# A change to a kernel

A Trainium2 kernel in raw Bass. Each change is traced through the code before it is run; then its result is given, and at the end why.

## The inputs

From the reference program:

~~~python
D_MODEL = 1024
BATCH = 1
SEQ = 512
DEPTH = 2
DEC_BATCH = 8
DEC_SEQ = 1
PAST_LEN = 1024
PAGE_SIZE = 128
N_MIXERS = 2
N_CONV_LAYERS = (DEPTH + 1) // 2
N_ATTN_LAYERS = DEPTH // 2
SC_WIDTH = 3
GROUPS = ((128, 1), (512, 4), (2048, 16))
N_GROUPS = len(GROUPS)
H_SLOT = 8
HEAD_DIM = 64
ATTN_WIDTH = H_SLOT * HEAD_DIM
QKV_WIDTH = N_GROUPS * 3 * ATTN_WIDTH
N_BUCKETS = 32
MAX_DISTANCE = 2048
QB = 128
D_FF = 2816
FFN_CONV_WIDTH = 3
EPS = 1e-6
SCALE = HEAD_DIM ** -0.5
NEG = -1e30
kernel_name = 'hybrid_shortconv_dilated_swa_convffn_step'
_drawn_inputs = setup_inputs
def setup_inputs(seed: int = 0) -> dict:
    key = jax.random.key(seed)
    ks = jax.random.split(key, 24)
    def nrm(k, shape, scale):
        return scale * jax.random.normal(k, shape, jnp.float32)
    buf = [min(win, PAST_LEN) for win, _ in GROUPS]
    return {
        'x_prompt': nrm(ks[0], (BATCH, SEQ, D_MODEL), 1.0),
        'x_sample': nrm(ks[1], (DEC_BATCH, DEC_SEQ, D_MODEL), 1.0),
        'state_sc_conv': nrm(ks[2], (N_CONV_LAYERS, DEC_BATCH, SC_WIDTH - 1, D_MODEL), 1.0),
        'cache_kv_d1': nrm(ks[3], (N_ATTN_LAYERS, DEC_BATCH, buf[0], 2, H_SLOT, HEAD_DIM), 1.0),
        'cache_kv_d4': nrm(ks[4], (N_ATTN_LAYERS, DEC_BATCH, buf[1], 2, H_SLOT, HEAD_DIM), 1.0),
        'cache_kv_d16': nrm(ks[5], (N_ATTN_LAYERS, DEC_BATCH, buf[2], 2, H_SLOT, HEAD_DIM), 1.0),
        'state_ffn_conv': nrm(ks[6], (DEPTH, DEC_BATCH, FFN_CONV_WIDTH - 1, D_FF), 1.0),
        'norm_mix': 1.0 + nrm(ks[7], (DEPTH, D_MODEL), 0.02),
        'norm_ffn': 1.0 + nrm(ks[8], (DEPTH, D_MODEL), 0.02),
        'sc_w_in': nrm(ks[9], (N_CONV_LAYERS, D_MODEL, 3 * D_MODEL), D_MODEL ** -0.5),
        'sc_conv_w': nrm(ks[10], (N_CONV_LAYERS, SC_WIDTH, D_MODEL), SC_WIDTH ** -0.5),
        'sc_w_out': nrm(ks[11], (N_CONV_LAYERS, D_MODEL, D_MODEL), D_MODEL ** -0.5),
        'attn_w_qkv': nrm(ks[12], (N_ATTN_LAYERS, D_MODEL, QKV_WIDTH), D_MODEL ** -0.5),
        'attn_q_norm': 1.0 + nrm(ks[13], (N_ATTN_LAYERS, HEAD_DIM), 0.02),
        'attn_k_norm': 1.0 + nrm(ks[14], (N_ATTN_LAYERS, HEAD_DIM), 0.02),
        'attn_w_out': nrm(ks[15], (N_ATTN_LAYERS, ATTN_WIDTH, D_MODEL), ATTN_WIDTH ** -0.5),
        'rel_bias': nrm(ks[16], (N_BUCKETS, N_GROUPS * H_SLOT), 0.5),
        'ffn_w_gate': nrm(ks[17], (DEPTH, D_MODEL, D_FF), D_MODEL ** -0.5),
        'ffn_w_up': nrm(ks[18], (DEPTH, D_MODEL, D_FF), D_MODEL ** -0.5),
        'ffn_conv_w': nrm(ks[19], (DEPTH, FFN_CONV_WIDTH, D_FF), FFN_CONV_WIDTH ** -0.5),
        'ffn_conv_b': nrm(ks[20], (DEPTH, D_FF), 0.02),
        'ffn_w_down': nrm(ks[21], (DEPTH, D_FF, D_MODEL), D_FF ** -0.5),
    }
def setup_inputs(seed=0):
    import zlib
    import numpy as np
    out = dict(_drawn_inputs(seed))
    spreads = {}
    factors = {'attn_q_norm': 8.0, 'attn_k_norm': 4.128, 'ffn_conv_b': 5.049}
    for name, (base, spread) in spreads.items():
        noise = np.random.default_rng([zlib.crc32(name.encode()), seed]).standard_normal(out[name].shape)
        drawn = base * np.exp(spread * noise) if base else spread * noise
        out[name] = __import__('jax').numpy.asarray(drawn.astype(out[name].dtype))
    for name, factor in factors.items():
        out[name] = (out[name] * factor).astype(out[name].dtype)
    return out
~~~

## The kernel

This version passes the check below. Parts that the changes do not touch are left out, as marked.

~~~python
import math
from contextlib import ExitStack
import numpy as np
import concourse.bass as bass
from concourse import mybir
F32 = mybir.dt.float32
F32R = mybir.dt.float32r
ALU = mybir.AluOpType
ACT = mybir.ActivationFunctionType
AX_X = mybir.AxisListType.X
P = 128
D = 1024
# ... lines 13 to 15 left out
HALF = 260
# ... lines 17 to 19 left out
FK = FF // P
H = 8
DH = 64
AW = H * DH
# ... lines 24 to 37 left out
SCALE = DH ** -0.5
# ... lines 39 to 90 left out
class Chain:
    def __init__(self, eng, sem):
        self.eng, self.sem, self.base = eng, sem, 0
        self.it, self.per, self.local = 0, 0, 0
    def begin(self, it=0, per=0):
        self.it, self.per, self.local = it, per, 0
# ... lines 97 to 100 left out
    def end(self, iters=1):
        assert iters == 1 or self.local == self.per, (self.local, self.per)
        self.base += self.local * iters
def build(nc, x_prompt, x_sample, state_sc, cache1, cache4, cache16, state_ffn, norm_mix, norm_ffn, sc_w_in,
# ... lines 105 to 111 left out
    new_rows = nc.dram_tensor("new_rows", (NP_, 3, NG, NS, P), F32, kind="Internal").ap()
    bias_tab = nc.dram_tensor("bias_tab", (H, P, TBW), F32, kind="Internal").ap()
    with ExitStack() as ctx:
        def sb(name, shape, dt=F32):
            return ctx.enter_context(nc.sbuf_tensor(name, shape, dt))
        def sem(name):
            return ctx.enter_context(nc.semaphore(name))
        x = sb("x", [P, DK, 2, HALF])
        with ExitStack() as same:
            hh = same.enter_context(nc.sbuf_tensor("hh", [P, DK, 2, HALF], F32R))
            hl = same.enter_context(nc.sbuf_tensor("hl", [P, DK, 2, HALF], F32R))
        held = sb("held", [P, 2 * DK * 2 * HALF])
        r = sb("r", [P, 2, HALF])
        ssq = sb("ssq", [P, 2, HALF])
        wraw = sb("wraw", [P, 4, DK, P])
        wh = [sb(f"wh{s}", [P, DK, P], F32R) for s in range(2)]
# ... lines 128 to 133 stand in the diff
        t1 = sb("t1", [P, 2, HALF])
        params = sb("params", [P, NPC])
        hist_sc = sb("hist_sc", [P, 16, DK])
        hist_ffn = sb("hist_ffn", [P, 2, 16, FK])
        newh = sb("newh", [P, 18 * FK])
# ... lines 139 to 145 stand in the diff
        with ExitStack() as same:
            yh_r = same.enter_context(nc.sbuf_tensor("yh", [P, FK, 2, HALF], F32R))[:]
# ... lines 148 to 153 stand in the diff
            o = pos[0]
# ... lines 155 to 161 stand in the diff
        qk_t = attn(2 * TT).rearrange("p (t n) -> p t n", t=2)
        inv = attn(TT).rearrange("p (h n) -> p h n", h=2)
        v_t = attn(SEQ)
        pt = [attn(4 * P) for _ in range(2)]
        pos[0] = (FK + NYT) * 2 * HALF
        v_tok = attn(2 * NG * SEQ).rearrange("p (u g t d) -> p u g t d", u=2, g=NG, t=4)
        k_blocks = attn(2 * NG * SEQ).rearrange("p (u g n) -> p u g n", u=2, g=NG)
        tb = attn(2 * 2 * T0W).rearrange("p (j n) -> p j n", j=2)
        lg = [attn(4 * P) for _ in range(2)]
        samp_out = attn(2 * P)
        o32 = t1
        skv = sb("skv", [P, 3, NS, P])
        samp = sb("samp", [P, 3 * NG, NS])
        row_q = sb("row_q", [NG * NS, P])
        row_kv = sb("row_kv", [2 * NG * NS, P])
        rb = sb("rb", [NB + 1, NG * H])
        key_bias = sb("key_bias", [P, NG, H])
        acc = ctx.enter_context(nc.psum_tensor("acc", [P, 2, 2, 512], F32))
        M = ctx.enter_context(nc.psum_tensor("M", [P, 2, 512], F32))
        N = ctx.enter_context(nc.psum_tensor("N", [P, 2, 512], F32))
# ... lines 182 to 200 left out
        pool_set = sem("pool_set")
# ... lines 202 to 210 left out
        ms_ready = sem("ms_ready")
        r_ready = sem("r_ready")
        u_ready = sem("u_ready")
        c0_ready = sem("c0_ready")
        rows_kept = sem("rows_kept")
        conv_done = sem("conv_done")
        silu_ready = sem("silu_ready")
        y_ready = sem("y_ready")
        yh_ready = sem("yh_ready")
        yl_ready = sem("yl_ready")
        rows_t = sem("rows_t")
        rows_tok = sem("rows_tok")
        vec_mm = sem("vec_mm")
        vec_sb = sem("vec_sb")
        vec_out = sem("vec_out")
        tab_out = sem("tab_out")
# ... lines 227 to 232 stand in the diff
        s_ready = sem("s_ready")
        neg_ready = sem("neg_ready")
        e_ready = sem("e_ready")
        inv_sum = sem("inv_sum")
        p_ready0 = sem("p_ready0")
        p_ready1 = sem("p_ready1")
        pt_ready = sem("pt_ready")
        pt_kept = sem("pt_kept")
        o_ready = sem("o_ready")
        o_kept = sem("o_kept")
        kv_ready = sem("kv_ready")
        kv_kept = sem("kv_kept")
        kv_out = sem("kv_out")
        k_kept = sem("k_kept")
        rowq_t = sem("rowq_t")
        rowq_kept = sem("rowq_kept")
# ... lines 249 to 286 left out
        stages, at = [], (0, 0, [0] * 4)
# ... lines 288 to 314 left out
        OUT = slice(2 * P, 3 * P)
        wo_h = yh_r[:, NYT:NYT + 2].rearrange("p f h n -> p (f h n)")[:, 0:DK * P].rearrange("p (m n) -> p m n", m=DK)
        wo_l = yl_r[:, NYT:NYT + 2].rearrange("p f h n -> p (f h n)")[:, 0:DK * P].rearrange("p (m n) -> p m n", m=DK)
# ... lines 318 to 332 left out
        def x_bank(m):
            return (M[:, 0], M[:, 1], N[:, 0], N[:, 1])[m % 4].rearrange("p (h n) -> p h n", h=2)
        def x_square(m):
            return (t1[:], sq)[m % 2] if m else ssq[:]
        def sample_rows(s, h2):
            return B0[s, 2 * P + h2:4 * P:QB + 2].rearrange("p (h n) -> p h n", h=2)
        def wo_bank(m):
            return (M, N, acc[:, 1], M, N, M, N, M)[m]
        WO_FREED = (None, None, None, 0, 1, 3, 4, 5)
        block = ctx.enter_context(nc.Block())
        @block.sync
        def _(sp):
# ... lines 345 to 353 left out
            for i in range(4):
                s = slice(i * D // 4, (i + 1) * D // 4)
# ... lines 356 to 373 left out
            for i in range(2):
                sp.dma_start(gq[i * DH:(i + 1) * DH, 0:1], q_norm.rearrange("o d -> d o")).then_inc(gains_in, 16)
                sp.dma_start(gq[i * DH:(i + 1) * DH, 1:2], k_norm.rearrange("o d -> d o")).then_inc(gains_in, 16)
# ... lines 377 to 438 left out
            def cache_rows(ps, g, kv, dst, done):
                src = caches[g][0].rearrange("b (n s) k h d -> n s b k (h d)", s=GROUPS[g][1])[:, 0, :, kv, :]
                sp.dma_start(dst[0:NBACK[g]], src[:, :, ps * P:(ps + 1) * P]).then_inc(done, 16)
            def fresh_rows(ps, kv, dst, done):
                sp.dma_start(dst[NBACK[2]:SK[2]], new_rows[ps, 1 + kv]).then_inc(done, 16)
            def query_rows(ps, g, dst, done):
                n = P if g < 2 else NBACK[2] + 1
                q = new_rows[ps, 0]
                sp.dma_start(dst[0:n].rearrange("p b d -> p (b d)"),
                             q[g:g + 1].rearrange("g b d -> g (b d)").partition_broadcast(n)
                             .rearrange("p o n -> p (o n)")).then_inc(done, 16)
                if g == 2:
                    sp.dma_start(dst[n:SK[2]], q[0:2]).then_inc(done, 16)
            def pair_rows_out(p):
                sp.wait_ge(kv_kept, 3 * p + 3)
                sp.wait_ge(k_kept, 3 * p + 3)
                cols = slice(p * P, (p + 1) * P)
# ... lines 456 to 458 left out
                for i in range(NCLS):
                    part, col = slice(i * QB, (i + 1) * QB), p * P + i * QB
# ... lines 461 to 463 left out
                for g in (1, 2):
# ... lines 465 to 467 left out
                    for i in range(NCLS):
                        part, col = slice(i * QB, (i + 1) * QB), p * P + i * QB
# ... lines 470 to 512 left out
            for cc in range(9 * NP_):
                p, c = divmod(cc, 9)
                if cc == 1:
                    sp.wait_ge(yl_ready, DK + FK)
                    for g in range(2):
                        s = slice(g * P, g * P + P)
# ... lines 519 to 571 left out
            sp.wait_ge(row_ready, 1)
            y = y_sample.rearrange("b s n -> (b s) n").rearrange("b (m i n) -> b m i n", m=DK, i=NCLS)
            for i in range(NCLS):
                sp.dma_start(y[:, 0:DK - 1, i, :], row_blocks[i * QB:i * QB + NS]).then_inc(out_done, 16)
            last = slice((DK - 1) * P, D)
            y = y_prompt[0].rearrange("(t p) n -> p t n", p=P)[:, :, last]
            sp.wait_ge(fin_tok_act, 1)
            sp.dma_start(y[:, 0:2], tok_last[:, 0:2]).then_inc(out_done, 16)
            sp.wait_ge(fin_tok, 1)
            sp.dma_start(y[:, 3], tok_last[:, 3]).then_inc(out_done, 16)
            sp.wait_ge(fin_rows, 1)
            sp.dma_start(y_sample.rearrange("(h b) s n -> b h (s n)", h=2)[:, :, last], rows_last) \
                .then_inc(out_done, 16)
            sp.wait_ge(kv_out, 16 * KV_LOADS * NP_)
            sp.wait_ge(out_done, OUT_ALL)
        @block.gpsimd
        def _(pool):
            pool.memset(ident[:], 0.0).then_inc(pool_set, 1)
            pool.memset(rms_ones[:], 1.0 / D).then_inc(pool_set, 1)
            pool.memset(head_ones[:], 1.0 / DH).then_inc(pool_set, 1)
# ... lines 592 to 597 stand in the diff
            plan = [(2, (KEEP[2] - 1) // 3, 3, 352), (1, KEEP[1] - 1, 1, 512), (0, KEEP[0] - 1, 1, 128)]
            with pool.Fori(0, NS) as b:
                n = 0
                for g, rows, pieces, desc in plan:
                    for i in range(pieces):
                        pool.wait_ge(chunk_used, b * 24 + (8 + 5 * n))
                        n += 1
                        lo = i * rows * row
                        pool.dma_start(
                            flat_out[g][bass.ds(b, 1), lo:lo + rows * row].rearrange("o (a c) -> (o a) c", a=desc),
                            flat_in[g][bass.ds(b, 1), lo + row:lo + row + rows * row]
                            .rearrange("o (a c) -> (o a) c", a=desc)).then_inc(copied, 16)
            pool.wait_ge(copied, 16 * NS * 5)
        GAIN = (PC_MIX, PC_FFN, PC_MIX + DK, PC_FFN + DK)
        def ahead(st, c):
            if not st.odd:
# ... lines 614 to 637 left out
        def _(act):
# ... lines 639 to 645 left out
            def split_hi(st, it, c):
                k = split_tiles(st, it, c)
                act.wait_ge(chunk_loaded[c % 4], st.loads(it, c))
                nc.scalar.activation(wh[c % 2][:, 0:k], wraw[:, c % 4, 0:k], ACT.Copy).then_inc(hi_done, 1)
# ... lines 650 to 656 left out
            def gained(norm, m, n):
# ... lines 658 to 661 left out
                nc.scalar.activation(hh[:, bass.ds(m, 1)], x[:, bass.ds(m, 1)], ACT.Copy,
# ... lines 663 to 665 left out
                nc.scalar.activation(sq, x[:, bass.ds(m, 1)].rearrange("p o h n -> p (o h) n"),
                                     ACT.Square).then_inc(sq_ready, 1)
# ... lines 668 to 671 left out
            def conv_act(v, f, hist, keep, nk, wcol, bcol):
                act.wait_ge(conv_done, v + 1)
                act.wait_ge(rows_kept, v + 1)
                ch.after(nc.scalar.activation(u_rows[:, :, 0:2],
                                              hist[:, :, bass.ds(f, 1)].rearrange("p (b w) o -> p b (w o)", w=2),
                                              ACT.Copy))
                act.wait_ge(u_ready, v + 1)
                if bcol is None:
                    nc.scalar.activation(cv[:], u[:, 0:CO], ACT.Copy,
# ... lines 681 to 685 left out
                nc.scalar.activation(k[:, 0:16].rearrange("p (b w) o -> p b (w o)", w=2), u_rows[:, :, 1:3], ACT.Copy)
                nc.scalar.activation(k[:, 16:18].rearrange("p w o -> p (w o)"), u[:, SEQ:SEQ + 2],
                                     ACT.Copy).then_inc(rows_kept, 1)
            def y_hi(n, slot):
                act.wait_ge(y_ready, n + 1)
                nc.scalar.activation(yh_r[:, bass.ds(slot, 1)].rearrange("p o h n -> p (o h) n"), y32[:],
                                     ACT.Copy).then_inc(yh_ready, 1)
            nc.scalar.preload_act_table_set("natural_log_exp_and_others")
            act.wait_ge(params_ready, 1)
            def x_high(m):
                act.wait_ge(xt_ready, m + 1)
                nc.scalar.activation(hh[:, m, :, 0:HP], x_bank(m), ACT.Copy,
                                     scale=params[:, PC_MIX + m:PC_MIX + m + 1]).then_inc(h_ready, 1)
            def x_copy(m):
                act.wait_ge(hl_ready, m + 1)
                nc.scalar.activation(x[:, m, :, 0:HP], x_bank(m), ACT.Copy).then_inc(x_odd, 1)
            x_high(0)
            act.wait_ge(chunk_loaded[0], 16)
            nc.scalar.activation(wh[0][:, 0:DK // 2], wraw[:, 0, 0:DK // 2], ACT.Copy).then_inc(hi_first, 1)
            x_high(1)
            nc.scalar.activation(wh[0][:, DK // 2:DK], wraw[:, 0, DK // 2:DK], ACT.Copy).then_inc(hi_done, 1)
# ... lines 707 to 717 left out
            for m in range(DK):
# ... lines 719 to 724 left out
                nc.scalar.activation(x_square(m), x[:, m], ACT.Square).then_inc(sq_ready, 1)
# ... lines 726 to 811 left out
                act.wait_ge(neg_ready, 2 * n + h2 + 1)
                nc.scalar.activation(lg[h2], lg[h2], ACT.Exp, bias=small[:, 8 * h2 + 1:8 * h2 + 2], scale=-1.0,
                                     accum_out=small[:, 8 * h2 + 2:8 * h2 + 3]).then_inc(e_ready, 1)
            def scale_unit(n):
                act.wait_ge(inv_sum, n + 1)
                nc.scalar.activation(lg[1], lg[1], ACT.Copy, scale=small[:, 11:12]).then_inc(p_ready1, 1)
            def pt_copy(n, bank, h2):
                act.wait_ge(pt_ready, 2 * n + h2 + 1)
                nc.scalar.activation(pt[h2], bank[:, h2, :], ACT.Copy).then_inc(pt_kept, 1)
            def pt_copies(n, bank):
                for h2 in range(2):
                    pt_copy(n, bank, h2)
            def head_rms(q):
                act.wait_ge(qms_ready, q + 1)
                if q:
                    act.wait_ge(norm_ready, q)
                ch.after(nc.scalar.activation(inv, N[:, :, 0:HALF], ACT.Ln, bias=small[:, 7:8]))
# ... lines 829 to 838 stand in the diff
                    act.wait_ge(kv_out, 16 * KV_LOADS * (p - 1))
                nc.scalar.activation(v_tok[:, p % 2, g], N[:, 1, :].rearrange("p (t d) -> p t d", t=4),
                                     ACT.Copy).then_inc(kv_kept, 1)
            def keep_queries(ps, bank):
                act.wait_ge(rowq_t, ps + 1)
                if ps:
                    act.wait_ge(rowq_out, 16 * ps)
                nc.scalar.activation(row_q[:], bank[0:NG * NS, 0:P], ACT.Copy).then_inc(rowq_kept, 1)
            def pair_y(pair):
                act.wait_ge(o_kept, pair * NCLS + NCLS)
                dst = yh_r[:, pair, :, 0:HP]
                nc.scalar.activation(dst, o32[:].rearrange("p h n -> p (h n)")[:, 0:SEQ]
                                     .rearrange("p (h n) -> p h n", h=2), ACT.Copy).then_inc(yh_ready, 1)
            def sample_exp(ps):
                act.wait_ge(samp_m, ps + 1)
                nc.scalar.activation(se, sl, ACT.Exp, bias=small[0:W, 4:5], scale=-1.0,
                                     accum_out=small[0:W, 5:6]).then_inc(samp_e, 1)
            def keep_values(ps):
                act.wait_ge(samp_v, ps + 1)
                nc.scalar.activation(samp_out, B0[:, 0:2 * P], ACT.Copy).then_inc(samp_o, 1)
            def sample_y(ps):
                act.wait_ge(samp_t, ps + 1)
                for h2 in range(2):
                    s = slice(h2 * DH, h2 * DH + DH)
                    last = nc.scalar.activation(yh_r[s, ps, :, HP:HALF], sample_rows(s, h2), ACT.Copy)
                last.then_inc(ys_hi, 1)
            for cc in range(9 * NP_):
                p, c = divmod(cc, 9)
# ... lines 867 to 872 stand in the diff
                    sample_exp(p - 1)
                if p and c and c % 2 == 0:
                    pt_copies(n, M)
                if c in ROWS and p >= ROWS[c][0]:
                    keep_kv(p - ROWS[c][0], ROWS[c][1])
                if p and c % 2:
                    exp_unit(n, 0)
                    exp_unit(n, 1)
# ... lines 881 to 888 stand in the diff
                if p and c == 8:
                    keep_values(p - 1)
            p, n0 = NP_ - 1, (NP_ - 1) * NCLS
            head_rms(6 * NP_ - 1)
            keep_queries(p, M[:, 0])
            step(S_QKV, 0, 9 * NP_ - 1)
            pair_y(p - 1)
            sample_y(p - 1)
            keep_kv(p, 2)
            for j in range(NCLS):
                exp_unit(n0 + j, 0)
                if j:
                    step(S_WO, 0, 2 * j - 1)
                exp_unit(n0 + j, 1)
                scale_unit(n0 + j)
                if j < NCLS - 1:
                    step(S_WO, 0, 2 * j)
                    pt_copies(n0 + j, N)
            sample_exp(p)
            pt_copies(n0 + 3, N)
            step(S_WO, 0, 6)
            act.wait_ge(wo3_in, 16)
            nc.scalar.activation(wo_h, wo_raw, ACT.Copy).then_inc(wo3_hi, 1)
# ... lines 912 to 916 left out
            def last_high(m):
                act.wait_ge(x_ready, m + (3 * DK + 1))
                nc.scalar.activation(hh[:, m], x[:, m], ACT.Copy,
                                     scale=params[:, GAIN[3] + m:GAIN[3] + m + 1]).then_inc(h_ready, 1)
            def last_square(m):
                if m >= 3:
                    act.wait_ge(ssq_ready, 3 * DK + m)
                nc.scalar.activation(x_square(m), x[:, m], ACT.Square).then_inc(sq_ready, 1)
# ... lines 925 to 939 left out
            def last_tokens(lo, hi, bank, n):
                act.wait_ge(fin_t, n)
                nc.scalar.activation(tok_last[:, lo:hi], bank[:, 0:(hi - lo) * P].rearrange("p (t n) -> p t n", n=P),
                                     ACT.Copy).then_inc(fin_tok_act, 1)
# ... lines 944 to 948 left out
        def _(dve):
            V = nc.vector
            ch = Chain(dve, dve_chain)
            def split_lo(st, it, c):
                dve.wait_ge(hi_done, st.chunk(it, c) + 1)
                k = split_tiles(st, it, c)
                V.tensor_tensor(wl[c % 2][:, 0:k], wraw[:, c % 4, 0:k], wh[c % 2][:, 0:k].bitcast(F32),
                                ALU.subtract).then_inc(split_done, 1)
# ... lines 957 to 961 left out
            def gained(norm, m, n, last=False):
# ... lines 963 to 965 left out
                V.scalar_tensor_tensor(out=hl[:, bass.ds(m, 1)].rearrange("p o h n -> p (o h) n"), in0=xm,
                                       scalar=params[:, bass.ds(m + GAIN[norm], 1)], in1=hm,
                                       op0=ALU.mult, op1=ALU.subtract).then_inc(hl_ready, 1)
                dve.wait_ge(sq_ready, n + 1)
                dve.wait_ge(ssq_ready, n + 1)
                V.tensor_tensor(ssq[:], ssq[:], sq, ALU.add).then_inc(ssq_ready, 1)
            def rms(norm):
                dve.wait_ge(ms_ready, 2 * norm + 1)
                V.tensor_scalar(r[:], N[:, :, 0:HALF], EPS, None, ALU.add).then_inc(ms_ready, 1)
# ... lines 975 to 989 left out
            def y_lo(n, slot):
                dve.wait_ge(yh_ready, n + 1)
                V.tensor_tensor(yl_r[:, bass.ds(slot, 1)].rearrange("p o h n -> p (o h) n"), y32[:],
                                yh[:, bass.ds(slot, 1)].rearrange("p o h n -> p (o h) n"),
                                ALU.subtract).then_inc(yl_ready, 1)
# ... lines 995 to 1004 left out
            V.tensor_copy(x[:, :, :, HP:HALF],
                          N[:, 1, 64:64 + DK * NS].rearrange("p (m h n) -> p m h n", m=DK, h=2)).then_inc(rows_split, 1)
# ... lines 1007 to 1009 left out
            V.tensor_tensor(gained_rows.rearrange("p m h n -> p m (h n)"),
                            N[:, 1, 64:64 + DK * NS].rearrange("p (m n) -> p m n", m=DK),
# ... lines 1012 to 1016 left out
            V.tensor_tensor(hl[:, :, :, HP:HALF], gained_rows, hh[:, :, :, HP:HALF].bitcast(F32),
                            ALU.subtract).then_inc(rows_split, 1)
            def x_low(m):
                dve.wait_ge(h_ready, m + 1)
                V.scalar_tensor_tensor(out=hl[:, m, :, 0:HP], in0=x_bank(m),
                                       scalar=params[:, PC_MIX + m:PC_MIX + m + 1],
                                       in1=hh[:, m, :, 0:HP].bitcast(F32), op0=ALU.mult,
                                       op1=ALU.subtract).then_inc(hl_ready, 1)
# ... lines 1025 to 1028 left out
            V.tensor_tensor(wl[0][:, 0:DK // 2], wraw[:, 0, 0:DK // 2], wh[0][:, 0:DK // 2].bitcast(F32),
                            ALU.subtract).then_inc(lo_first, 1)
# ... lines 1031 to 1033 left out
            V.tensor_tensor(wl[0][:, DK // 2:DK], wraw[:, 0, DK // 2:DK], wh[0][:, DK // 2:DK].bitcast(F32),
                            ALU.subtract).then_inc(split_done, 1)
# ... lines 1036 to 1059 left out
            for v in range(DK):
                it, j = v // 4, v % 4
                for c, dst in enumerate((bb[:], cc_[:], xx)):
# ... lines 1063 to 1068 left out
                    if v == 0 and c == 1:
                        dve.wait_ge(setup_t, 3)
                        V.tensor_copy(params[:, 7 * DK:NPC], N[:, 0, 0:8 * FK])
                        V.tensor_copy(params[:, 2 * DK:7 * DK], N[:, 0, 8 * FK + P:8 * FK + P + 5 * DK])
                        V.tensor_copy(hist_sc[:].rearrange("p x f -> p (x f)"), N[:, 0, 8 * FK:8 * FK + P])
                        V.tensor_copy(hist_ffn[:, 0].rearrange("p x f -> p (x f)"), N[:, 1, 0:16 * FK]) \
# ... lines 1075 to 1086 left out
                if v == 0:
                    dve.wait_ge(setup_t, 4)
                    V.tensor_copy(hist_ffn[:, 1].rearrange("p x f -> p (x f)"), N[:, 1, 0:16 * FK]) \
# ... lines 1090 to 1093 left out
            def rows_flush(n):
                dve.wait_ge(rows_t, n + 1)
                if n == 0:
                    V.tensor_copy(newh_tok[:, 0:P], N[:, 1, 0:P])
                    V.tensor_copy(newh_tok[0:16, P:2 * P], N[0:16, 1, P:2 * P]).then_inc(rows_tok, 1)
                else:
                    dve.wait_ge(out_done, 16 * (2 if n == 1 else 7 + 2 * NG))
                    nt = 18 * FK // 4
                    V.tensor_copy(newh_tok[0:nt, :], N[0:nt, 1, :]).then_inc(rows_tok, 1)
# ... lines 1103 to 1132 left out
            def ffn(layer, gu, dn, v0, x0, next_norm, rows_n):
# ... lines 1134 to 1148 left out
                def opened_gates():
                    ch.begin(0, 6)
                    for i, (gate, up) in enumerate(((acc[:, 0], acc[:, 1]), (M, N))):
# ... lines 1152 to 1235 left out
            def tile_out(cc):
# ... lines 1237 to 1246 left out
                                             sample(r), ALU.mult))
                    dve.sem_inc(acc_free, 1)
                    dve.sem_inc(qk_ready, 1)
                    return
                v = 3 * p + g
                if v:
                    dve.wait_ge(kv_ready, v)
                t = v_t
                if g == 0:
                    V.tensor_tensor(t.rearrange("p (h n) -> p h n", h=2), a[:, :, 0:HP], prompt(r), ALU.mult)
                else:
                    o = t.rearrange("p (c h n) -> p h n c", c=NCLS, h=2)
                    V.tensor_tensor(o, a[:, :, 0:HP].rearrange("p h (n c) -> p h n c", c=NCLS),
                                    prompt(r).rearrange("p h (n c) -> p h n c", c=NCLS), ALU.mult)
                if p and g == 0:
                    dve.wait_ge(row_t, p)
# ... lines 1263 to 1268 stand in the diff
                dve.wait_ge(inv_ready, q + 1)
                o = qka[:, p % 2, i, :]
                iv = inv.rearrange("p h n -> p (h n)")
                a, b = qk_t[:, q % 2, 0:SEQ], iv[:, 0:SEQ]
                if not (g == 0 and isk):
                    o = o.rearrange("p (c n) -> p n c", c=NCLS)
                    a = a.rearrange("p (n c) -> p n c", c=NCLS)
                    b = b.rearrange("p (n c) -> p n c", c=NCLS)
                V.scalar_tensor_tensor(out=o, in0=a, scalar=gq[:, isk:isk + 1], in1=b, op0=ALU.mult, op1=ALU.mult)
                if p and i < 2:
                    dve.wait_ge(*((row_t, p) if isk else (rowq_t, p)))
                V.scalar_tensor_tensor(out=new_row(p, isk, g), in0=qk_t[:, q % 2, SEQ:TT], scalar=gq[:, isk:isk + 1],
                                       in1=iv[:, SEQ:TT], op0=ALU.mult, op1=ALU.mult).then_inc(norm_ready, 1)
            def keep_keys(p, g):
                dve.wait_ge(norm_ready, 6 * p + 2 * g + 2)
                if p >= 2:
# ... lines 1285 to 1292 left out
            def pair_y(pair):
                dve.wait_ge(yh_ready, pair + (DK + FK + 1))
                V.tensor_tensor(yl_r[:, pair, :, 0:HP], o32[:].rearrange("p h n -> p (h n)")[:, 0:SEQ]
                                .rearrange("p (h n) -> p h n", h=2), yh[:, pair, :, 0:HP],
                                ALU.subtract).then_inc(yl_ready, 1)
# ... lines 1298 to 1324 left out
            def sample_pts(ps, bank):
                dve.wait_ge(samp_pt, ps + 1)
                t = bank[:, 0:NG * W].rearrange("p (g m) -> p g m", g=NG)
                V.tensor_copy(pts[:, 0:2, 0:W], t[:, 0:2])
                V.tensor_copy(pts[0:SK[2], 2, 0:W], t[0:SK[2], 2]).then_inc(samp_pts, 1)
            def sample_y(ps):
                dve.wait_ge(ys_hi, ps + 1)
                for h2 in range(2):
                    s = slice(h2 * DH, h2 * DH + DH)
                    last = V.tensor_tensor(yl_r[s, ps, :, HP:HALF], sample_rows(s, h2), yh[s, ps, :, HP:HALF],
                                           ALU.subtract)
                last.then_inc(ys_lo, 1)
            def keep_bias():
                dve.wait_ge(bias_mm, 1)
                V.tensor_copy(key_bias[:, 0:2], M[:, 0, 0:2 * H].rearrange("p (g h) -> p g h", g=2))
                V.tensor_copy(key_bias[0:SK[2], 2], M[0:SK[2], 0, 2 * H:3 * H]).then_inc(bias_kept, 1)
# ... lines 1341 to 1346 stand in the diff
                if cc:
                    tile_out(cc - 1)
                if p and c == 8:
                    sample_pts(p - 1, B0)
                if p and c % 2:
                    unit_max(n, 0)
                    unit_max(n, 1)
                if p and c == 1:
# ... lines 1355 to 1360 stand in the diff
                    unit_scale(n)
                    unit_inv(n)
                if p >= 2 and c == 0:
                    unit_o((p - 1) * NCLS - 1, B1)
# ... lines 1365 to 1370 stand in the diff
                    key_products(p - 1, 0)
                if p and c == 2:
                    key_sums(p - 1, 0)
                    key_products(p - 1, 1)
                if p and c == 4:
                    key_sums(p - 1, 1)
                    key_products(p - 1, 2)
                    key_sums(p - 1, 2)
                if p and c == 6:
                    sample_max(p - 1, B0)
                if p and c == 7:
                    sample_norm(p - 1)
                if p >= 2 and c == 0:
                    sample_y(p - 2)
                if cc == 5:
                    keep_bias()
# ... lines 1387 to 1430 left out
            V.tensor_tensor(wo_l, wo_raw, wo_h.bitcast(F32), ALU.subtract).then_inc(wo3_lo, 1)
# ... lines 1432 to 1439 left out
            def last_low(m):
                dve.wait_ge(x_ready, m + (3 * DK + 1))
                dve.wait_ge(h_ready, m + (3 * DK + 1))
                V.scalar_tensor_tensor(out=hl[:, m], in0=x[:, m], scalar=params[:, GAIN[3] + m:GAIN[3] + m + 1],
                                       in1=hh[:, m].bitcast(F32), op0=ALU.mult,
                                       op1=ALU.subtract).then_inc(hl_ready, 1)
# ... lines 1446 to 1467 left out
            V.tensor_copy(tok_last[:, 3], N[:, 0, 0:P]).then_inc(fin_tok, 1)
            V.tensor_copy(rows_last, N[0:HS, 1, 0:2 * P].rearrange("p (h n) -> p h n", h=2)).then_inc(fin_rows, 1)
        @block.tensor
        def _(pe):
            T = nc.tensor
            def transpose(out, in_):
                k = in_.shape[0]
                return T.transpose(out, in_, ident[0:k, 0:k])
            def products(st, it, c, par, nk, xh, xl, k0, first, last, inserts=None, free_d=2):
                g = st.chunk(it, c)
                pe.wait_ge(split_done, g + 5)
                for k in range(nk):
                    if inserts and k in inserts:
                        inserts[k]()
                    for n, (w, a) in enumerate(((wh, xh), (wh, xl), (wl, xh))):
                        for h2 in range(2):
                            ins = T.matmul(acc[:, par, h2, 0:HALF], w[c % 2][:, k, :], a[:, k0 + k, h2, :],
# ... lines 1485 to 1489 left out
            def mean_square(norm):
                pe.wait_ge(ssq_ready, (norm + 1) * DK + 1)
                for h2 in range(2):
                    ins = T.matmul(N[:, h2, 0:HALF], rms_ones[:], ssq[:, h2, :], start=True, stop=True)
# ... lines 1494 to 1500 left out
            def k_step(dst, c, k, xh, xl, first, last):
                for n, (w, a) in enumerate(((wh, xh), (wh, xl), (wl, xh))):
                    for h2 in range(2):
                        ins = T.matmul(dst[:, h2, 0:HALF], w[c % 2][:, k, :], a[:, k, h2, :],
                                       start=(first and n == 0), stop=(last and n == 2))
                return ins
            def warm(n):
                for _ in range(n):
                    T.matmul(acc[:, 1, 1, 0:P], ident[:], ident[:], start=True, stop=True)
# ... lines 1510 to 1520 left out
            pe.wait_ge(pool_set, 4)
# ... lines 1522 to 1525 left out
            for m in range(DK):
                ins = transpose(N[:, 1, 64 + m * NS:64 + (m + 1) * NS], xs_in[:, m * P:(m + 1) * P])
# ... lines 1528 to 1534 left out
            for m in range(DK):
# ... lines 1536 to 1542 left out
                else:
                    for n, (w, a) in enumerate(((wh, hh), (wh, hl), (wl, hh))):
# ... lines 1545 to 1549 left out
                        for h2 in range(2):
                            T.matmul(acc[:, 0, h2, 0:HALF], w[0][:, 0, :], a[:, 0, h2, :], start=(n == 0), stop=False)
# ... lines 1552 to 1563 left out
            for k in range(DK):
                if k == 4:
                    mean_square(0)
                if k == 6:
# ... lines 1568 to 1570 left out
                    transpose(N[:, 0, 8 * FK + P:8 * FK + P + 5 * DK], rows[0:5 * DK, 0, :])
                    for i in range(2):
                        transpose(N[:, 0, i * 4 * FK:(i + 1) * 4 * FK], rows[0:4 * FK, 1 + i, :])
                    transpose(N[:, 0, 8 * FK:8 * FK + P], rows[:, 3, :])
                    for j in range(3):
                        n = min(P, 16 * FK - j * P)
                        ins = transpose(N[:, 1, j * P:j * P + n], rows[0:n, 4 + j, :])
# ... lines 1578 to 1580 left out
            def state_rows():
                pe.wait_ge(params_ready, 2)
                for j in range(3):
                    n = min(P, 16 * FK - j * P)
                    ins = transpose(N[:, 1, j * P:j * P + n], rows[0:n, 7 + j, :])
# ... lines 1586 to 1593 left out
            for c in range(2):
                free_acc(S_OUT, 0, c)
                pe.wait_ge(split_done, S_OUT.chunk(0, c) + 5)
                for k in range(DK - 1):
                    k_step(acc[:, c], c, k, yh_r, yl_r, k == 0, False)
            pe.wait_ge(yl_ready, DK)
            for c in range(2):
                k_step(acc[:, c], c, DK - 1, yh_r, yl_r, False, True).then_inc(chunk_used, 1)
            pe.wait_ge(rows_kept, DK + 1)
            pe.wait_ge(params_ready, 3)
            transpose(N[:, 1, 0:P], newh[:, 0:P])
            transpose(N[0:16, 1, P:2 * P], newh[:, P:P + 16]).then_inc(rows_t, 1)
            pe.wait_ge(rb_in, 32)
            pe.wait_ge(gain_ready, 1)
            for g, j, lo, w in ((0, 0, 0, 512), (0, 1, 512, 512), (1, 2, V0, 256), (2, 2, V0 + 256, 256)):
                ins = T.matmul(M[QB * j:QB * j + H, 0, lo % 512:lo % 512 + w], rb[:, g * H:(g + 1) * H],
                               hotb[:, lo:lo + w], start=True, stop=True)
            ins.then_inc(vec_mm, 1)
            for c in range(2, 4):
                free_acc(S_OUT, 0, c)
                products(S_OUT, 0, c, c % 2, DK, yh_r, yl_r, 0, True, True)
            for c in range(4):
                free_acc(S_OUT, 1, c)
                products(S_OUT, 1, c, c % 2, DK, yh_r, yl_r, 0, True, True)
            pe.wait_ge(rows_tok, 1)
            pe.wait_ge(vec_sb, 1)
            def ffn(layer, gu, dn, y0, norm):
# ... lines 1621 to 1634 left out
                for j in range(4):
                    ins = transpose(N[0:nt, 1, j * P:(j + 1) * P], newh[:, j * nt:(j + 1) * nt])
                ins.then_inc(rows_t, 1)
                def down(it, c):
# ... lines 1639 to 1646 left out
                    products(dn, it, c, (c // 3) % 2, k1 - k0, yh_r, yl_r, k0, c % 3 == 0, c % 3 == 2, waits)
# ... lines 1648 to 1659 left out
            def unit_logits(n):
# ... lines 1661 to 1663 left out
                heads = (slice(0, DH), slice(DH, P))
# ... lines 1665 to 1669 left out
                for t in range(4):
                    q0, k0 = cls * P + QB * t, max(t - 1, 0) * P
                    for h2, s in enumerate(heads):
                        T.matmul(M[QB * t:QB * t + QB, h2, 0:2 * P], k[s, 0, q0:q0 + QB], k[s, 1, k0:k0 + 2 * P],
                                 start=True, stop=True)
                cq = slice(cls * P, (cls + 1) * P)
                for i in (1, 2):
                    for t in range(4):
                        q0 = cls * P + QB * t
                        for h2, s in enumerate(heads):
                            ins = T.matmul(M[QB * t:QB * t + QB, h2, (i + 1) * P:(i + 2) * P],
                                           k[s, 2 * i, q0:q0 + QB], k[s, 2 * i + 1, cq], start=True, stop=True)
                ins.then_inc(s_ready, 1)
            def unit_transpose(n, bank):
                for h2 in range(2):
                    pe.wait_ge((p_ready0, p_ready1)[h2], n + 1)
                    for j, src in enumerate((1, 0, 2, 3)):
                        ins = transpose(bank[:, h2, j * P:(j + 1) * P], lg[h2][:, src * P:(src + 1) * P])
                    ins.then_inc(pt_ready, 1)
            def unit_values(n):
# ... lines 1690 to 1692 left out
                    pe.wait_ge(o_kept, n)
                pe.wait_ge(pt_kept, 2 * n + 2)
                heads = (slice(0, DH), slice(DH, P))
                for i in (1, 2):
                    for h2, s in enumerate(heads):
                        T.matmul(B1[s, OUT], v[:, i, cls, s], pt[h2][:, (i + 1) * P:(i + 2) * P],
                                 start=(i == 1), stop=False)
                for t in range(4):
                    for h2, s in enumerate(heads):
                        if t == 0:
                            lo, hi, e = 0, 2 * QB, pt[h2][:, P:P + 2 * QB]
                        elif t < 3:
                            lo, hi = QB * t, QB * (t + 2)
                            e = pt[h2][:, lo:lo + 2 * (P + QB)].rearrange("p (x n) -> p x n", x=2)[:, :, 0:QB]
                        else:
                            lo, hi, e = QB * t, P, pt[h2][:, QB * t:P]
# ... lines 1709 to 1720 stand in the diff
                    pe.wait_ge(inv_ready, 6 * p + (-1 if c == 0 else 0 if c == 1 else 2 * (c // 3) - 1 + c % 3))
                elif p or c > 2:
                    pe.wait_ge(kv_kept, 3 * p + c // 3)
            def kv_transpose(p, g):
                pe.wait_ge(acc_free, S_QKV.tile(0, 9 * p + 3 * g + 2) + 3)
                for t in range(4):
                    ins = transpose(N[:, 1, t * P:(t + 1) * P], v_t[:, t * P:(t + 1) * P])
                ins.then_inc(kv_ready, 1)
            def query_row_transpose(ps):
                pe.wait_ge(norm_ready, 6 * ps + 5)
                transpose(M[0:NG * NS, 0, 0:P], samp[:, 0:NG].rearrange("p t b -> p (t b)")).then_inc(rowq_t, 1)
            def row_transpose(ps):
                transpose(B0[0:2 * NG * NS, OUT], samp[:, NG:3 * NG].rearrange("p t b -> p (t b)")).then_inc(row_t, 1)
            def sample_logits(ps, bank):
                if ps:
                    pe.wait_ge(ys_lo, ps)
# ... lines 1737 to 1746 left out
            def sample_values(ps):
# ... lines 1748 to 1754 left out
                for i in range(2):
                    for g in range(NG):
                        for t in range(4):
                            ins = T.matmul(B0[QB * t:QB * t + QB, i * P:i * P + P], pts[0:SK[g], g, :],
# ... lines 1759 to 1765 left out
            def sample_bias():
                pe.wait_ge(hots_in, 16 * 5)
                for g in range(2):
                    T.matmul(M[:, 0, g * H:g * H + H], hots[:, g * P:g * P + P], rb[0:NB, g * H:g * H + H],
                             start=True, stop=True)
                for g in range(NG):
                    o = 2 * P + g * SK[2]
                    ins = T.matmul(M[0:SK[2], 0, 2 * H:3 * H], hots[:, o:o + SK[2]], rb[0:NB, g * H:g * H + H],
                                   start=(g == 0), stop=(g == NG - 1))
                ins.then_inc(bias_mm, 1)
            for cc in range(9 * NP_):
# ... lines 1777 to 1787 left out
                    unit_logits(n)
                    if c == 1:
                        row_transpose(p - 1)
                    else:
                        unit_values(n - 1)
                if p and c == 8:
                    sample_probs(p - 1, B0)
                if p and c and c % 2 == 0:
                    unit_transpose(n, M)
                if p >= 2 and c == 0:
                    unit_values((p - 1) * NCLS - 1)
                if c in SUMS and p >= SUMS[c][0]:
                    n_read(p, c)
                    head_sums(6 * (p - SUMS[c][0]) + SUMS[c][1])
                if p and c == 0:
                    query_row_transpose(p - 1)
                if p >= 2 and c == 0:
# ... lines 1805 to 1810 stand in the diff
                def last_sums():
                    sample_values(NP_ - 2)
                    n_read(NP_, 0)
                    head_sums(6 * NP_ - 1)
                    pe.wait_ge(pt_kept, 2 * (NP_ - 1) * NCLS)
                    query_row_transpose(NP_ - 1)
                inserts = None
                if cc == 0:
                    inserts = first_chunk(2)
                elif cc == 9 * NP_ - 1:
                    inserts = {4: last_sums}
                elif p and c == 8:
                    inserts = {4: lambda ps=p - 1: sample_values(ps)}
                free_acc(S_QKV, 0, cc, 2 if cc < 9 else 1)
                products(S_QKV, 0, cc, par(cc), DK, hh, hl, 0, True, True, inserts)
            def part_products(m, inserts=None):
                free_acc(S_WO, 0, m, 1)
                products(S_WO, 0, m, 0, NP_ - 1, yh_r, yl_r, 0, True, True, inserts)
# ... lines 1829 to 1841 left out
            for j in range(NCLS - 1):
                unit_transpose(n0 + j, N)
# ... lines 1844 to 1850 left out
            unit_transpose(n0 + 3, N)
# ... lines 1852 to 1857 left out
            for _ in range(3):
                T.matmul(N[:, 0, 0:P], ident[:], ident[:], start=True, stop=True)
            def last_output(m):
                if m >= 3:
                    pe.wait_ge(x_ready, WO_FREED[m] + (3 * DK + 1))
                for i, (w, a) in enumerate(((wo_h, yh_r), (wo_h, yl_r), (wo_l, yh_r))):
                    for h2 in range(2):
                        ins = T.matmul(wo_bank(m)[:, h2, 0:HALF], w[:, m, :], a[:, NP_ - 1, h2, :],
# ... lines 1866 to 1908 left out
            for k in range(DK):
                ins = k_step(N, 1, k, hh, hl, k == 0, k == DK - 1)
            ins.then_inc(chunk_used, 1)
            ffn(1, S_GU1, S_DN1, DK + FK + NP_, None)
            def last_transposes(h2, bank0, bank1, n):
                pe.wait_ge(fin_x, h2 + 1)
                transpose(N[0:HS, 1, h2 * P:(h2 + 1) * P], x[:, DK - 1, h2, HP:HALF])
                for j, bank in enumerate((bank0, bank1)):
# ... lines 1917 to 1921 left out
            for h2 in range(2):
                for k in range(k1 - k0):
                    if h2 and k == 5:
                        last_transposes(0, M[:, 0, 0:P], M[:, 0, P:2 * P], 0)
                    for n, (w, a) in enumerate(((wh, yh_r), (wh, yl_r), (wl, yh_r))):
                        ins = T.matmul(acc[:, 1, h2, 0:HALF], w[1][:, k, :], a[:, k0 + k, h2, :],
                                       start=False, stop=(k == k1 - k0 - 1 and n == 2))
                ins.then_inc(half_done, 1)
            last_transposes(1, M[:, 1, 0:P], N[:, 0, 0:P], 2)
# ... lines 1931 to 1933 left out
_OUTS = [(1, SEQ, D), (NS, 1, D), (1, 1, 2, D)] + [(1, 1, min(w, SEQ), 2, H, DH) for w, _ in GROUPS] + \
    [(2, 1, 2, FF), (1, NS, 2, D)] + [(1, NS, k, 2, H, DH) for k in KEEP] + [(2, NS, 2, FF)]
def kernel(**inputs):
# ... lines 1937 to 1948 left out
    for i, shape in enumerate(_OUTS):
# ... lines 1950 to 1953 left out
~~~

## The check

Each version is built for the chip and then run in the instruction-level simulator with its race detector on. The run must end, and the outputs must be finite and agree with the reference within bounds. A version can fail by a data race, a semaphore race, a deadlock, NaN or inf, wrong values, a read of memory that it has not written, or a refusal by the build. The simulator fills memory that was never written with NaN and refuses most reads of bytes that still belong to an earlier tile.

## Change 1, to the kernel above

~~~diff
--- before.py
+++ after.py
@@ -128,6 +128,8 @@
         wl = [sb(f"wl{s}", [P, DK, P], F32R) for s in range(2)]
         u = sb("u", [P, CW])
         cv = sb("cv", [P, CO])
+        with ExitStack() as same:
+            sq_low = same.enter_context(nc.sbuf_tensor("sq_low", [P, 2, HALF], F32R))[:]
         sv = sb("sv", [P, CO])
         sq = sv[:, 0:2 * HALF].rearrange("p (h n) -> p h n", h=2)
         y32 = sb("y32", [P, 2, HALF])
@@ -139,7 +141,8 @@
         newh_tok = sb("newh_tok", [P, 4 * P])
         ident = sb("ident", [P, P])
         rms_ones = sb("rms_ones", [P, P])
-        head_ones = sb("head_ones", [P, DH])
+        head_ones = sb("head_ones", [P, P])
+        head_ones_r = sb("head_ones_r", [P, P], F32R)
         gq = sb("gq", [P, 2])
         small = sb("small", [P, 16])
         ACTB = 2 * FK * 2 * HALF
@@ -148,6 +151,7 @@
             yl_r = same.enter_context(nc.sbuf_tensor("yl", [P, FK, 2, HALF], F32R))[:]
         big = sb("big", [P, ACTB])
         yh = yh_r.bitcast(F32)
+        sq_high = yl_r[:, FK - 1]
         NYT = NP_
         pos = [NYT * 2 * HALF]
         def attn(cols):
@@ -155,7 +159,7 @@
             if o < FK * 2 * HALF < o + cols:
                 o = (FK + NYT) * 2 * HALF
             pos[0] = o + cols
-            assert pos[0] <= ACTB, pos[0]
+            assert pos[0] <= ACTB - 2 * HALF, pos[0]
             return big[:, o:o + cols]
         TT = SEQ + NS
         qka = attn(2 * 6 * SEQ).rearrange("p (u t n) -> p u t n", u=2, t=6)
@@ -227,6 +231,9 @@
         tb_in = sem("tb_in")
         qk_ready = sem("qk_ready")
         qsq_ready = sem("qsq_ready")
+        qsq_hi = sem("qsq_hi")
+        qsq_lo = sem("qsq_lo")
+        ones_ready = sem("ones_ready")
         qms_ready = sem("qms_ready")
         inv_ready = sem("inv_ready")
         norm_ready = sem("norm_ready")
@@ -592,6 +599,10 @@
             pool.wait_ge(pool_set, 3)
             pool.affine_select(out=ident[:], in_=ident[:], compare_op=ALU.not_equal, fill=1.0, base=0,
                                pattern=[[-1, P]], channel_multiplier=1).then_inc(pool_set, 1)
+            pool.wait_ge(pool_set, 4)
+            pool.memset(head_ones[0:DH, DH:P], 0.0).then_inc(pool_set, 1)
+            pool.wait_ge(pool_set, 5)
+            pool.memset(head_ones[DH:P, 0:DH], 0.0).then_inc(pool_set, 1)
             flat_in = [c.rearrange("l b n k h d -> (l b) (n k h d)") for c in caches]
             flat_out = [c.rearrange("l b n k h d -> (l b) (n k h d)") for c in s_kv]
             row = 2 * AW
@@ -829,10 +840,12 @@
                 nc.scalar.activation(inv, inv, ACT.Exp, scale=-0.5).then_inc(inv_ready, 1)
             def squares(q):
                 act.wait_ge(qk_ready, q + 1)
+                if q:
+                    act.wait_ge(qms_ready, q)
                 t = qk_t[:, q % 2, :].rearrange("p (h n) -> p h n", h=2)
-                nc.scalar.activation(sq[:, 0], t[:, 0], ACT.Square)
-                nc.scalar.activation(sq[DH:P, 1], t[0:DH, 1], ACT.Square)
-                nc.scalar.activation(sq[0:DH, 1], t[DH:P, 1], ACT.Square).then_inc(qsq_ready, 1)
+                nc.scalar.activation(sq, t, ACT.Square).then_inc(qsq_ready, 1)
+                act.wait_ge(qsq_ready, q + 1)
+                nc.scalar.activation(sq_high, sq, ACT.Copy).then_inc(qsq_hi, 1)
             def keep_kv(p, g):
                 act.wait_ge(kv_ready, 3 * p + g + 1)
                 if p >= 2:
@@ -867,6 +880,8 @@
                 n = (p - 1) * NCLS + (c - 1) // 2
                 if cc:
                     step(S_QKV, 0, cc - 1)
+                if c % 3 == 1:
+                    squares(6 * p + 2 * (c // 3))
                 if p and c == 0:
                     keep_queries(p - 1, M[:, 0])
                 if p and c == 7:
@@ -881,8 +896,8 @@
                     scale_unit(n)
                 if c in SUMS and p >= SUMS[c][0]:
                     head_rms(6 * (p - SUMS[c][0]) + SUMS[c][1])
-                if c % 3:
-                    squares(6 * p + 2 * (c // 3) + c % 3 - 1)
+                if c % 3 == 2:
+                    squares(6 * p + 2 * (c // 3) + 1)
                 if p >= 2 and c == 0:
                     pair_y(p - 2)
                     sample_y(p - 2)
@@ -1263,6 +1278,9 @@
                 ch.after(V.tensor_tensor(new_row(p, 2, g).rearrange("p (h n) -> p h n", h=2), a[:, :, HP:HALF],
                                          sample(r), ALU.mult))
                 dve.sem_inc(acc_free, 1)
+            def squares_low(q):
+                dve.wait_ge(qsq_hi, q + 1)
+                V.tensor_tensor(sq_low, sq, sq_high.bitcast(F32), ALU.subtract).then_inc(qsq_lo, 1)
             def normalise(p, i):
                 g, isk = i // 2, i % 2
                 q = p * 6 + i
@@ -1341,6 +1359,8 @@
             dve.wait_ge(gain_ready, 2)
             ch.begin()
             V.memset(pts, 0.0)
+            dve.wait_ge(pool_set, 6)
+            V.tensor_copy(head_ones_r[:], head_ones[:]).then_inc(ones_ready, 1)
             for cc in range(9 * NP_):
                 p, c = divmod(cc, 9)
                 n = (p - 1) * NCLS + (c - 1) // 2
@@ -1355,6 +1375,8 @@
                     keep_rows(p - 1)
                 if cc:
                     splits(S_QKV, 0, cc - 1)
+                if c % 3 == 1:
+                    squares_low(6 * p + 2 * (c // 3))
                 if p and c % 2:
                     if c > 1:
                         unit_o(n - 1, B1)
@@ -1365,6 +1387,8 @@
                     pair_y(p - 2)
                 if c in SUMS and p >= SUMS[c][0]:
                     normalise(p - SUMS[c][0], SUMS[c][1])
+                if c % 3 == 2:
+                    squares_low(6 * p + 2 * (c // 3) + 1)
                 if c in KEYS and p >= KEYS[c][0]:
                     keep_keys(p - KEYS[c][0], KEYS[c][1])
                 if p and c == 1:
@@ -1709,12 +1733,10 @@
                         ins = T.matmul(B1[s, OUT][:, lo:hi], v[:, 0, t, s], e, start=False, stop=(t == 3))
                 ins.then_inc(o_ready, 1)
             def head_sums(q):
-                pe.wait_ge(qsq_ready, q + 1)
-                heads = (slice(0, DH), slice(DH, P))
-                for h2 in range(2):
-                    for h, s in enumerate(heads):
-                        ins = T.matmul(N[s, h2, 0:HALF], head_ones[heads[h ^ h2], 0:DH], sq[heads[h ^ h2], h2, :],
-                                       start=True, stop=True)
+                for i, (s32, done) in enumerate(((sq_high, qsq_hi), (sq_low, qsq_lo))):
+                    pe.wait_ge(done, q + 1)
+                    for h2 in range(2):
+                        ins = T.matmul(N[:, h2, 0:HALF], head_ones_r[:], s32[:, h2, :], start=(i == 0), stop=(i == 1))
                 ins.then_inc(qms_ready, 1)
             def n_read(p, c):
                 if c in (3, 4, 6, 7, 0, 1):
@@ -1805,6 +1827,8 @@
                     sample_transpose(p - 2)
                 if cc == 5:
                     sample_bias()
+                if cc == 1:
+                    pe.wait_ge(ones_ready, 1)
                 if p and c == 6:
                     pe.wait_ge(row_kept, p)
                     sample_logits(p - 1, B0)
~~~

### Trace

1. The diff, in order.
 - `sq_low`: an F32R `[P, 2, HALF]` tensor inside an `ExitStack` that closes before `sv` is allocated.
 - `head_ones` grows to `[P, P]`; `head_ones_r` is a new F32R tensor.
 - `sq_high = yl_r[:, FK - 1]`; the `attn` assert now stops 2*HALF columns short of `ACTB`.
 - Semaphores `qsq_hi`, `qsq_lo`, `ones_ready`.
 - Two gpsimd memsets, taking `pool_set` to 5 and 6.
 - ACT `squares`: one Square, then a Copy into `sq_high`; the calls move.
 - DVE `squares_low`, and a copy into `head_ones_r`.
 - PE `head_sums`: four F32R matmuls into N; a wait on `ones_ready` at cc 1.

2. Where does `sq_low` lie? The stack closes, then `sv = sb("sv", [P, CO])` takes the next space, as `held` follows `hh`/`hl` and `big` follows `yh`/`yl`. So `sq_low` lies on the first 520 columns of `sv`, and `sq = sv[:, 0:2 * HALF]`. The DVE subtract therefore runs in place, `sq_low = sq - sq_high`. Does in-place corrupt? Output and in0 have the same address and shape, with no shifted overlap, and `tensor_tensor` has no mode that splits one source over both ports, so each element is read before its own write. Nothing needs the full `sq` afterwards: ACT's Copy precedes `qsq_hi`, and `head_sums` reads only the two parts.

3. Does anything else sit in the last slot of `yl`? It is columns 22360 to 22879 of `big` (FK = 22, ACTB = 22880). With NYT = 4, the first half runs 2080 + 6144 + 1040 + 520 + 512 + 1024 = 11320, under 11440. The second starts at 13520; `v_tok` and `k_blocks` bring it to 19664, `lg` and `samp_out` add 1280, and `tb` adds 4*T0W. The assert holds for T0W up to 354. T0W's line is left out; group 0 has 256 logit columns, and 256 would give 21968. Views of `big` made outside `attn` would also be in left-out lines.

4. Slot 21 in time. FFN layer 0 reads it in PE `down`. The first `sq_high` write follows `qk_ready` 1, raised by DVE `tile_out(0)` after PE finished QKV chunk 0, later in PE's queue than `down`; PE matmuls finish in program order by the Trainium skill's TensorE page. At the far end, layer 1's DVE `y_lo` to slot 21 follows DVE's wait for the last `inv_ready`, itself after the last `qms_ready`. Both edges are ordered.

5. Head sums arithmetic. Before, half 1 was stored with heads swapped and the matmul unswapped it. Now `sq` keeps t's layout and `head_ones` must be block diagonal. The memsets zero `[0:64, 64:128]` and `[64:128, 0:64]`, leaving 1/64 on both diagonal blocks. N[:, h2] then holds each head's mean on its own partitions, the former result. 1/64 is exact, and high plus low carries the square. 2*260 columns equal TT = 520, so both parts are written in full.

6. Gpsimd order. Three memsets raise `pool_set` to 3, affine_select waits 3 and raises 4; the new memsets wait 4 and 5. The first fill of `head_ones` is thus complete before its overwrite. PE's `wait_ge(pool_set, 4)` still follows the affine_select; 5 cannot come before 4. DVE waits 6 before reading `head_ones`. `ones_ready` has one increment; PE meets it at cc 1.

7. Is the first `head_sums` before that PE wait? `SUMS` is left out, but `n_read` dates the N users: for c 2, 5, 8 it waits `kv_kept` 3p + c//3, and for c 3, 4, 6, 7, 0, 1 `inv_ready`. At p 0, c 2 it waits for nothing. At c 3 it waits `inv_ready` 6p+1, so q 0 is at c 2 and q 1 at c 3; c 4 waits 6p+2 and is a V transpose. Continuing: q 2 at c 5, q 3 at c 6, q 4 at c 8, q 5 at the next c 0, matching `last_sums`. The first is at cc 2, after the wait at cc 1.

8. First trips. cc 1: ACT does `step`, then `squares(0)` after `qk_ready` 1, from DVE `tile_out(0)` in the same cc. Square raises `qsq_ready` to 1; ACT waits for it before Copy, covering the same-engine read. DVE after `splits` waits `qsq_hi` 1, then raises `qsq_lo`. PE at cc 2 starts N with the high part and adds the low. cc 2: ACT runs `head_rms(0)`, then `squares(1)` with `qms_ready` 1; DVE runs `normalise(0)`, then `squares_low(1)`. PE reads q 1 at cc 3. Every wait points at work already reachable.

9. A middle trip, p 1, c 1, cc 10. DVE: `tile_out(9)`, both `unit_max`, `keep_rows(0)`, splits, `squares_low(6)`. ACT: `step`, `squares(6)` with `qms_ready` 6, which `head_rms(5)` at c 0 already needed, then `exp_unit`. Could DVE and ACT block each other? `unit_max` needs PE's logits, `squares(6)` needs only `tile_out(9)` and PE at c 0, and exp comes after. No cycle. At c 4, `squares(8)` needs `qms_ready` 8, from PE at c 3. That closes too.

10. Last trip, cc 35. PE's `head_sums(22)` precedes the products; ACT does `head_rms(22)` then `squares(23)`; DVE does `normalise(22)` then `squares_low(23)`. PE's insert at k = 4 meets `qsq_hi` 24 and `qsq_lo` 24. ACT's `keep_values` follows `squares(23)`, so the insert's `samp_v` is not needed first. Post-loop `head_rms(23)` follows.

11. Reuse races. `squares(q)` rewrites `sq` after `qms_ready` q, carried by the last matmul of `head_sums(q-1)`. That matmul waited `qsq_lo` q, so DVE's in-place write and its read of `sq_high` are behind it too. The next Copy to `sq_high` sits under the same wait. `qk_t` is read by Square only, before `qsq_ready`.

12. Accumulation. i = 0 starts each N bank, i = 1 adds without start; no other PE write to N falls between. Each output is 260 columns in one bank. Operand kinds are F32R on both sides, written by ACT Copy or DVE under F32R names. The DVE inputs both start at partition 0.

13. Space. Growth is 256 + 512 bytes per partition; `sq_low` is covered by `sv`. The full total depends on left-out constants.

14. Weighing. No fault follows from the printed lines. The riskiest new access is the in-place low part read by PE while ACT may square the next tile; `act.wait_ge(qms_ready, q)` closes it. What remains is the room in `big` and SBUF and any unseen user of the tail slot. The forecast is a pass.

Verdict before the run: it passes the check (chance of passing: 82 in 100).

### Result

The version passed the check. It also gave the right result on a Trainium2 chip.

## Why change 1 passed

A near version failed with a data race:

~~~text
RaceCondition: Serialization hazard (Pool instruction with Q7 core 4 writing SBUF partitions 64-79 then Pool instruction with Q7 core 0 writing SBUF partitions 64-79): the earlier instruction is Pool instruction #6 and engine Pool is only synchronized with Pool instructions through #4 when the current instruction issues; two Q7 cores both reading, or both writing, the same 16 SBUF partitions at the same time can corrupt data and hang the Pool engine (seen on trn2 hardware). Make the Pool engine wait for the earlier instruction's completion before it issues the current one.
Earlier instruction:
[cut]
~~~

From that version to this one:

~~~diff
--- before.py
+++ after.py
@@ -596,11 +596,12 @@
             pool.memset(ident[:], 0.0).then_inc(pool_set, 1)
             pool.memset(rms_ones[:], 1.0 / D).then_inc(pool_set, 1)
-            pool.memset(head_ones[0:DH, DH:P], 0.0)
-            pool.memset(head_ones[DH:P, 0:DH], 0.0)
-            pool.memset(head_ones[0:DH, 0:DH], 1.0 / DH)
-            pool.memset(head_ones[DH:P, DH:P], 1.0 / DH).then_inc(pool_set, 1)
+            pool.memset(head_ones[:], 1.0 / DH).then_inc(pool_set, 1)
             pool.wait_ge(pool_set, 3)
             pool.affine_select(out=ident[:], in_=ident[:], compare_op=ALU.not_equal, fill=1.0, base=0,
                                pattern=[[-1, P]], channel_multiplier=1).then_inc(pool_set, 1)
+            pool.wait_ge(pool_set, 4)
+            pool.memset(head_ones[0:DH, DH:P], 0.0).then_inc(pool_set, 1)
+            pool.wait_ge(pool_set, 5)
+            pool.memset(head_ones[DH:P, 0:DH], 0.0).then_inc(pool_set, 1)
             flat_in = [c.rearrange("l b n k h d -> (l b) (n k h d)") for c in caches]
             flat_out = [c.rearrange("l b n k h d -> (l b) (n k h d)") for c in s_kv]
@@ -1359,4 +1360,5 @@
             ch.begin()
             V.memset(pts, 0.0)
+            dve.wait_ge(pool_set, 6)
             V.tensor_copy(head_ones_r[:], head_ones[:]).then_inc(ones_ready, 1)
             for cc in range(9 * NP_):
@@ -1828,6 +1830,4 @@
                 if cc == 1:
                     pe.wait_ge(ones_ready, 1)
-                if cc == 1:
-                    pe.wait_ge(ones_ready, 1)
                 if p and c == 6:
                     pe.wait_ge(row_kept, p)
~~~

The place most easily broken is the block-diagonal `head_ones`. Its second overwrite, `pool.memset(head_ones[DH:P, 0:DH], 0.0)`, starts at partition 64, so Q7 core 0 writes partitions 64-79. The full-height memsets before it start at partition 0, where core 4 writes those partitions.

The deciding rule comes from the message: two Q7 cores may not both write the same 16 partitions at once, so Pool must wait for the earlier instruction's completion. The Trainium skill's GPSIMD page agrees that consecutive Pool instructions are no barrier between cores.

The near version issued its block memsets directly after the full-height `ident` and `rms_ones` memsets, with no wait between. The message names cores and partitions, not source lines; the pair is likely the `rms_ones` memset followed by the `[DH:P, 0:DH]` memset.

Here `pool.wait_ge(pool_set, 3)` covers the three full-height memsets. `pool.wait_ge(pool_set, 4)` covers the `affine_select`, also full height, and so stands between every core-4 write of 64-79 and the start-64 memset. `pool.wait_ge(pool_set, 5)` orders it after the start-0 half, whose rows are disjoint.

The `head_ones` fill is ordered before both overwrites as well. The added lines run without the race.

The trace in hindsight. The forecast was right. Step 6 decided it: it ran the `pool_set` counts 3, 4, 5 and 6 and found every fill complete before its overwrite. It treated this as plain ordering and did not see that the core serving a partition changes with the start partition, which is the hazard those waits close.

Step 11 is false where it says "`qk_t` is read by Square only". `normalise` also reads it, as `qk_t[:, q % 2, 0:SEQ]` and `qk_t[:, q % 2, SEQ:TT]`.

Steps 3 and 13 left T0W and the full SBUF total to omitted lines, and step 7 inferred `SUMS` from `n_read`. The clean build settles the room in `big` and SBUF.

To carry over. When Pool instructions with different start partitions write the same partitions, recount which Q7 core serves each block of 16, and check that a wait on the earlier instruction's completion stands before the later one issues.
